# A change to a kernel

A Trainium2 kernel in Tile. Each change is traced through the code before it is run; then its result is given, and at the end why.

## The inputs

From the reference program:

~~~python
D_MODEL = 1024
BATCH = 1
SEQ = 512
DEPTH = 2
N_A = DEPTH // 2
N_B = DEPTH - N_A
POOL_WINDOWS = (2, 4, 8, 16)
N_POOL_GROUPS = len(POOL_WINDOWS)
GROUP_CH = D_MODEL // N_POOL_GROUPS
HEAD_DIM = 64
N_Q_HEADS = D_MODEL // HEAD_DIM
N_KV_HEADS = 4
Q_PER_KV = N_Q_HEADS // N_KV_HEADS
WINDOW = 128
BLOCK = 128
ROPE_THETA = 10000.0
ATTN_SCALE = 1.0 / math.sqrt(HEAD_DIM)
NEG_INF = -1e30
D_FF = 2816
CONV_WIDTH = 3
RMS_EPS = 1e-6
DEPTH_2 = 1
PLE_DIM = 256
M_HEADS = 4
M_HEAD_DIM = 128
M_WIDTH = M_HEADS * M_HEAD_DIM
M_CHUNK = 64
A_HEADS = 8
A_KV_GROUPS = 2
A_HEAD_DIM = 64
A_WIDTH = A_HEADS * A_HEAD_DIM
KV_WIDTH = A_KV_GROUPS * A_HEAD_DIM
CMP_BLOCK = 32
CMP_STRIDE = 16
CMP_HIDDEN = 128
SEL_BLOCK = 64
N_SELECT = 16
WINDOW_2 = 512
A_Q_BLOCK = 32
ALIBI_MAX = 8.0
MIX_WIDTH = M_WIDTH + A_WIDTH
IN_WIDTH = 4 * M_WIDTH + 2 * M_HEADS + A_WIDTH + 6 * KV_WIDTH + 3 * A_HEADS
D_FF_2 = 2048
EPS = 1e-6
NEG = -1e30
BIG = 1e30
_drawn_inputs = setup_inputs
def setup_inputs(seed=0):
    out = dict(first_inputs(seed))
    for name, value in second_inputs(seed + 1).items():
        if name != "x":
            out[name + "_2"] = value
    return out
def setup_inputs(seed=0):
    import zlib
    import numpy as np
    out = dict(_drawn_inputs(seed))
    spreads = {}
    factors = {'ffn_conv_b': 3.301,
     'ln1_g_2': 3.012,
     'mlstm_norm_g_2': 6.759,
     'cmp_pos_k_2': 8.0,
     'cmp_pos_v_2': 27.941,
     'cmp_k_w1_2': 3.596,
     'cmp_k_w2_2': 3.654,
     'ln2_g_2': 3.13,
     'conv_b_2': 8.0,
     'ple_norm_g_2': 64.0}
    for name, (base, spread) in spreads.items():
        noise = np.random.default_rng([zlib.crc32(name.encode()), seed]).standard_normal(out[name].shape)
        drawn = base * np.exp(spread * noise) if base else spread * noise
        out[name] = __import__('jax').numpy.asarray(drawn.astype(out[name].dtype))
    for name, factor in factors.items():
        out[name] = (out[name] * factor).astype(out[name].dtype)
    return out
~~~

## The kernel

This version passes the check below. Parts that the changes do not touch are left out, as marked.

~~~python
import math
import numpy as np
import concourse.bass as bass
import concourse.tile as tile
from concourse import mybir
F32 = mybir.dt.float32
F32R = mybir.dt.float32r
I32 = mybir.dt.int32
AF = mybir.ActivationFunctionType
OP = mybir.AluOpType
AX = mybir.AxisListType
P, T, D = 128, 512, 1024
KD = D // P
PARTS = ((0, 7), (7, 14), (14, 22))
NF = 22
NEG = -1e30
EPS = 1e-6
HALVES = ((0, 256), (256, 512))
def _kt(w, cols, k0=0, k1=None):
    k = w.shape[0] // P
    return w.reshape(k, P, -1)[k0:k1][:, :, cols].transpose(1, 0, 2).reshape(P, -1)
def _sl(a, n):
    return np.arange(a, a + n)
_VECS = {}
_NV = 0
def _v(name, n):
    global _NV
    _VECS[name] = _NV
    _NV += n
for _n in ("mix_pre0", "mix_post0", "mix_pre1", "mix_post1", "ffn_pre0", "ffn_post0", "ffn_pre1", "ffn_post1",
           "kv_norm", "pool_scale", "ln1", "ln2", "ple", "final"):
    _v(_n, KD)
for _l in (0, 1):
    for _t in range(3):
        _v(f"cw{_l}{_t}", 2 * NF)
    _v(f"cb{_l}", 2 * NF)
for _t in range(3):
    _v(f"cw2{_t}", 16)
_v("cb2", 16)
_v("mn", 4)
_v("mgb", 1)
for _n in ("pek0", "pek1", "pev0", "pev1"):
    _v(_n, 16)
_CC = {}
_NC = 0
def _c(name, n):
    global _NC
    _CC[name] = _NC
    _NC += n
_c("ident", 128)
_c("invf", 1)
_c("sgn", 1)
_c("rowvalid", 1)
_NC_SMALL = _NC
_c("mask2", 512)
_c("sel", 512)
_c("dist", 512)
_c("sident", 1024)
_c("biasc", 1024)
_c("band", 2560)
def _consts():
    c = np.zeros((P, _NC), np.float32)
    p = np.arange(P)
    put = lambda n, a: c.__setitem__((slice(None), slice(_CC[n], _CC[n] + a.shape[1])), a)
# ... lines 65 to 71 stand in the diff
        rel = p[None] - p[:, None]
        inside = (rel >= 0) & (rel < w)
        band[:, g, 0] = inside / w - np.eye(P)
        band[:, g, 1] = band[:, g, 3] = (rel + P < w) / w
        first = inside / np.minimum(p + 1, w)[None] - np.eye(P)
        hi = ((first.astype(np.float32).view(np.int32) + 0x800) & ~0xFFF).view(np.float32)
        band[:, g, 2], band[:, 4, g] = hi, first - hi
    put("band", band.reshape(P, 2560))
    rel = 128 + p[:, None] - np.arange(256)[None]
    m = np.where((rel >= 0) & (rel < 128), 0.0, NEG)
    put("mask2", np.concatenate([m, m], 1))
    sel = np.zeros((P, 512))
    for h in range(4):
        sel[h, h * 128:(h + 1) * 128] = 1.0
    put("sel", sel)
    dd = np.arange(512)[None] - 384 - p[:, None]
    put("dist", np.where(dd <= 0, dd, NEG))
    sl = np.exp2(-np.arange(1, 9, dtype=np.float64))
    put("sident", np.concatenate([s * np.eye(P) for s in sl], 1))
    b = np.full((P, 4, 8, 32), NEG)
    n = np.arange(31)
    for i in range(4):
        d = (128 * i + p[:, None]) - (16 * n[None] + 31)
        for h in range(8):
            b[:, i, h, :31] = np.where(d >= 0, -sl[h] * d, NEG)
    put("biasc", b.reshape(P, 1024))
    return c
def _layout(i):
    g = {k: np.asarray(v) for k, v in i.items()}
    f = np.float32
    vec = np.zeros((P, _NV), f)
    def put(name, a):
        a = a.reshape(-1, P).T
        vec[:, _VECS[name]:_VECS[name] + a.shape[1]] = a
    for l in (0, 1):
        put(f"mix_pre{l}", g["mix_pre_g"][l])
        put(f"mix_post{l}", g["mix_post_g"][l])
        put(f"ffn_pre{l}", g["ffn_pre_g"][l])
        put(f"ffn_post{l}", g["ffn_post_g"][l])
        for t in range(3):
            put(f"cw{l}{t}", g["ffn_conv_w"][l, t])
        put(f"cb{l}", g["ffn_conv_b"][l])
    put("kv_norm", g["kv_norm_g"])
    put("pool_scale", g["pool_scale"][0])
    put("ln1", g["ln1_g_2"][0])
    put("ln2", g["ln2_g_2"][0])
    put("ple", g["ple_norm_g_2"][0])
    put("final", g["final_g_2"])
    for t in range(3):
        put(f"cw2{t}", g["conv_w_2"][0, t])
    put("cb2", g["conv_b_2"][0])
    put("mn", g["mlstm_norm_g_2"][0])
    vec[0:4, _VECS["mgb"]] = g["mlstm_gate_bias_2"][0, :4]
    vec[32:36, _VECS["mgb"]] = g["mlstm_gate_bias_2"][0, 4:]
    for n, s in (("pek", "cmp_pos_k_2"), ("pev", "cmp_pos_v_2")):
        pe = g[s][0].reshape(16, 2, 64)
        for v in (0, 1):
            a = pe[:, ::-1] if v else pe
            vec[:, _VECS[f"{n}{v}"]:_VECS[f"{n}{v}"] + 16] = a.reshape(16, P).T
    o = {"vec": vec, "cst": _consts()}
    o["sinks"] = g["sinks"][0:1].reshape(1, 16)
    o["pos"] = g["positions"].reshape(1, T)
    o["xt"] = g["x"][0].reshape(4, P, D)
    o["xT"] = g["x"][0].T
    o["pT"] = g["p_2"][0, 0].T
    w = g["w_ple_proj_2"][0]
    o["wpp"] = np.stack([np.concatenate([_kt(w, _sl(128 * (4 * c + j), 128)) for j in range(4)], 1) for c in range(2)])
    w = g["pool_w"][0]
    o["wpool"] = np.stack([np.concatenate([_kt(w[2 * c + q], _sl(128 * j, 128)) for q in range(2) for j in range(2)], 1)
                           for c in range(2)])
    for l in (0, 1):
        w = g["ffn_w_in"][l]
        o[f"wup{l}"] = np.stack([_kt(w, _sl(128 * (j + NF * s), 128)) for j in range(NF) for s in (0, 1)])
        w = g["ffn_w_out"][l]
        for n, (a, b) in enumerate(PARTS):
            o[f"wdn{l}{n}"] = np.stack([_kt(w, _sl(128 * j, 128), a, b) for j in range(KD)])
    w = g["w_kv"]
    o["wkvk"] = np.stack([_kt(w, _sl(128 * j, 128)) for j in range(2)])
    o["wkvv"] = np.stack([_kt(w, _sl(256, 256), 4 * c, 4 * c + 4) for c in range(2)])
    perm = np.concatenate([np.concatenate([_sl(64 * (4 * (2 * kp + b) + q), 64) for b in (0, 1)])
                           for kp in (0, 1) for q in range(4)])
    w = g["w_q"][0]
    o["wq"] = np.stack([_kt(w, perm[128 * j:128 * j + 128]) for j in range(8)])
    w = g["w_o"][0][perm]
    half2 = lambda w: np.stack([np.concatenate([_kt(w, _sl(128 * (2 * c + j), 128), 4 * h, 4 * h + 4) for j in (0, 1)], 1)
                                for h in (0, 1) for c in range(4)])
    o["wo"] = half2(w)
    w = g["w_in_2"][0]
    zg = np.zeros((D, P), f)
    zg[:, 0:4] = w[:, 2048:2052]
    zg[:, 32:36] = w[:, 2052:2056]
    zg[:, 64:88] = w[:, 3336:3360]
    o["wzg"] = _kt(zg, _sl(0, 128))[None]
    o["wzm"] = np.stack([_kt(w, _sl(c + 128 * h, 128)) for c in (0, 512, 1536) for h in range(4)])
    o["wzmv"] = np.stack([_kt(w, _sl(1024, 512), 2 * c, 2 * c + 2) for c in range(4)])
    aperm = np.concatenate([np.concatenate([_sl(64 * (4 * b + r), 64) for b in (0, 1)]) for r in range(4)])
    o["wzc"] = np.stack([_kt(w, _sl(c, 128)) for c in (2568, 2696, 2824, 3080)])
    o["wzav"] = np.stack([_kt(w, np.concatenate([_sl(2952, 128), _sl(3208, 128)]), 4 * c, 4 * c + 4) for c in range(2)])
    o["wzaq"] = np.stack([_kt(w, 2056 + aperm[128 * r:128 * r + 128]) for r in range(4)])
    o["wc1"] = np.stack([_kt(g[n][0], _sl(0, 128), 8 * c, 8 * c + 8) for n in ("cmp_k_w1_2", "cmp_v_w1_2")
                         for c in range(2)])
    k2, v2 = g["cmp_k_w2_2"][0], g["cmp_v_w2_2"][0]
    o["wc2"] = np.concatenate([k2, k2, v2], 1)[None]
    w = g["w_out_2"][0]
    w = np.concatenate([w[:512], w[512 + aperm]], 0)
    o["wout"] = half2(w)
    w = g["w_up_2"][0]
    o["wup2"] = np.stack([_kt(w, _sl(128 * j + 2048 * s, 128)) for j in range(16) for s in (0, 1)])
    w = g["w_down_2"][0]
    o["wdn2"] = np.stack([_kt(w, _sl(128 * j, 128), 8 * h, 8 * h + 8) for h in (0, 1) for j in range(8)])
    w = g["w_ple_gate_2"][0]
    o["wgate"] = np.stack([_kt(w, _sl(128 * j, 128)) for j in range(8)])
    return {k: np.ascontiguousarray(v) for k, v in o.items()}
NT = 64
RING = 6
SIDE = {mybir.EngineType.Activation, mybir.EngineType.DVE, mybir.EngineType.Pool, mybir.EngineType.PE}
LONG = "p0pSvuuwpuupwuusuSwu"
POOL = "wDw0pwSpwXuvuuusuuwSuuw"
SQ_LAG = 2
TAIL = 4
_E = mybir.EngineType
ENG = {"noPE": {_E.Activation, _E.DVE, _E.Pool}, "AD": {_E.Activation, _E.DVE}}
MODE = {"*": None, "embed": "noPE", "pool": "noPE"}
# ... lines 195 to 200 stand in the diff
           ("avc", 0), ("nd", 3), ("aks", 0), ("c1k", 0), ("akw", 0), ("c1k", 1), ("fac", 0), ("aq", 0), ("c1v", 0),
           ("fin", 0), ("aq", 1), ("c1v", 1), ("aq", 2), ("c2", 0), ("aq", 3), ("av", 0)]
M_COLS = {"zq": 0, "zk": 1, "zo": 2}
Z_COLS = {"akc": 0, "avc": 1, "aks": 2, "akw": 3}
FULL = slice(0, T)
class Kernel:
    def __init__(self, tc, a, outT):
        self.tc, self.nc, self.a, self.outT = tc, tc.nc, a, outT
    def t(self, name, dt=F32):
        return self.tp.tile([P, T], dt, tag="t", name=name)
    def tr(self, name):
        return self.t(name, F32R)
    def bank(self, name, tag="mm"):
        return self.pp.tile([P, T], F32, tag=tag, name=name, bufs=self.pbufs[tag])
    def small(self, name, n=16):
        return self.cp.tile([P, n], F32, name=name, tag=f"small{n}", bufs=8)
    def col(self, name, j=0):
        o = _VECS[name] + j
        return self.vec[:, o:o + 1]
    def cst(self, name, n, j=0):
        o = _CC[name] + j
        return self.cs[:, o:o + n]
    def const_r(self, name, n=512, lo=0):
        d = self.tr(f"{name}{lo}")
        self.nc.gpsimd.dma_start(d[:, :n], self.a["cst"][:, _CC[name] + lo:_CC[name] + lo + n])
        return d
    def hi(self, hi, src, scale=None):
        if scale is None:
            self.nc.scalar.activation(hi, src, AF.Copy)
        else:
            self.nc.scalar.activation(hi, src, AF.Copy, scale=scale)
    def lo(self, lo, src, hi, scale=None, eng=None):
        nc = self.nc
        if scale is None:
            (eng or nc.vector).tensor_sub(lo, src, hi.bitcast(F32))
        else:
            nc.vector.scalar_tensor_tensor(lo, src, scale, hi.bitcast(F32), op0=OP.mult, op1=OP.subtract)
    def split(self, hi, lo, src, scale=None):
        self.hi(hi, src, scale)
        self.lo(lo, src, hi, scale)
    def later(self, fn):
        self.queue.append(fn)
    def flush(self):
        q, self.queue = self.queue, []
        for fn in q:
            fn()
    def plan(self):
        a, w = self.a, []
        def add(name, rows=None, gain=None, per=KD):
            n, _, f = a[name].shape
            for r in (range(n) if rows is None else rows):
                w.append((a[name][r], f, gain and (gain, r * per if per < KD else 0, per)))
        def ffn(l):
            done = 0
            for n, (_, b) in enumerate(PARTS):
                upto = min(2 * b + 2, 2 * NF)
                add(f"wup{l}", range(done, upto))
                add(f"wdn{l}{n}")
                done = upto
        add("wpp", range(0, 1))
        add("wpool")
        add("wpp", range(1, 2))
        ffn(0)
        add("wkvk", [0], "kv_norm")
        add("wq", range(0, 3), "mix_pre1")
# ... lines 266 to 273 left out
        for n, i in M_ORDER:
            if n in ("c1k", "c1v"):
                add("wc1", [i + 2 * (n == "c1v")])
            elif n == "c2":
                add("wc2")
            elif n == "av":
                add("wzav")
            elif n == "aq":
                add("wzaq", [i])
            elif n in Z_COLS:
                add("wzc", [Z_COLS[n]])
            elif n in M_COLS:
# ... lines 286 to 294 left out
        self.W, self.wi, self.wdma, self.wsplit, self.gained = w, 0, [], [], 0
        self.queue, self.hb = [], {}
    def fetch(self, n):
        while len(self.wdma) < min(n, len(self.W)):
            i = len(self.wdma)
            ap, f, _ = self.W[i]
# ... lines 301 to 303 left out
    def gains(self):
        while self.gained < min(len(self.wdma), len(self.wsplit) + 2):
            i = self.gained
            _, f, gain = self.W[i]
# ... lines 308 to 313 left out
    def prep(self, n, pool=None):
        while len(self.wsplit) < min(n, len(self.W)):
# ... lines 316 to 318 left out
            f = self.W[i][1]
# ... lines 320 to 339 left out
        mm(ps, wh, ah, start=start, stop=False)
        mm(ps, wh, al, start=False, stop=False)
        mm(ps, wl, ah, start=False, stop=stop)
    def gemm(self, ps, ws, act, k0=0, r=(0, T), hooks=None):
        k, n = k0, sum(q for _, _, q in ws)
        for hi, lo, q in ws:
# ... lines 346 to 352 left out
    def group_k(self, head, k, r=(0, T)):
        s = slice(*r)
        for ps, (hi, lo), act in head:
# ... lines 356 to 383 left out
    def boundary(self, gpost, f, acc, tail, product, evac, target, step, order, extra=None):
# ... lines 385 to 387 left out
        def products(h, tiles):
            s = slice(*HALVES[h])
            for o in tiles:
                ps = self.half_bank(o - tail[0])
                product(ps, o, HALVES[h])
# ... lines 393 to 449 left out
        with self.tc.manual_schedule(engines=SIDE):
            products(0, tail)
            wi = self.wi
            for c in order:
# ... lines 454 to 457 left out
                elif c in "wv" and len(self.wsplit) < wi + RING:
                    self.prep(len(self.wsplit) + 1, c == "w")
                elif c == "S":
                    spreads(0 if 0 not in spread else 1)
                elif c in "DX":
                    extra[c]()
                elif c in "0s":
                    stats(0 if c == "0" else 1)
                elif c == "u":
# ... lines 467 to 504 left out
              tc.tile_pool(name="ps", bufs=1, space=bass.MemoryType.PSUM) as pp):
# ... lines 506 to 520 left out
    def setup(self):
# ... lines 522 to 558 left out
        for i in range(4):
            u = cp.tile([P, 2 + T], F32, name=f"u{i}")
# ... lines 561 to 563 left out
    def embed(self):
        nc = self.nc
        self.pd = self.dp.tile([KD, P, T], F32, name="pd")
# ... lines 567 to 580 left out
        hi, lo = self.w(ahead=0)
# ... lines 582 to 616 left out
    def pool_layer(self):
# ... lines 618 to 638 left out
        for c in range(KD):
# ... lines 640 to 643 left out
            elif c == 3:
# ... lines 645 to 647 left out
            elif c == 5:
                self.normed_split(3)
        ws = [self.w(ahead=0), self.w(ahead=0)]
        def product(ps, o, r):
            hi, lo = ws[o // 4]
            q = slice(256 * (o % 4), 256 * (o % 4) + 256)
            self.gemm(ps, [(hi[:, q], lo[:, q], 2)], act, 2 * (o // 2), r)
# ... lines 655 to 659 left out
        self.boundary("mix_post0", f, acc, list(range(KD)), product, evac, self.ffn_targets("ffn_pre0"), self.ffn_step,
# ... lines 661 to 665 left out
    def head_step(self, h, k):
        r = HALVES[h]
        if h == 0 and k == 0:
            self.heads = [(self.bank(f"hd{c}"), self.w(ahead=0)) for c in range(3)]
# ... lines 670 to 679 left out
    def conv_in(self, ps, names, bias, j):
# ... lines 681 to 685 left out
        nc.scalar.activation(c, u[:, 2:], AF.Identity, scale=self.col(names + "2", j), bias=self.col(bias, j))
        return u, c
    def conv_out(self, uc, names, j):
        nc = self.nc
        u, c = uc
        nc.vector.scalar_tensor_tensor(c, u[:, 1:1 + T], self.col(names + "1", j), c, op0=OP.mult, op1=OP.add)
        nc.vector.scalar_tensor_tensor(c, u[:, 0:T], self.col(names + "0", j), c, op0=OP.mult, op1=OP.add)
        return c
    def up_pair(self, j, banks, l, hid):
        nc = self.nc
        names, bias = f"cw{l}", f"cb{l}"
        st = {}
        def product():
            ps = self.bank("up")
            hi, lo = self.w()
            hooks = self.hooks.pop(0) if self.hooks else None
            self.gemm(ps, [(hi, lo, KD)], self.A, hooks=hooks)
            self.flush()
            return ps
# ... lines 705 to 719 left out
        if banks is None:
            gate(product())
            val(product())
# ... lines 723 to 725 left out
    def up_first(self, l, hid):
# ... lines 727 to 730 left out
        for _ in range(2):
# ... lines 732 to 739 left out
    def ffn(self, l, make_targets, step, side=None):
# ... lines 741 to 763 left out
            self.up_pair(j, None, l, hid)
        self.flush()
        a, b = PARTS[-1]
        acc = self.t("acc")
        ws = {}
        def product(ps, o, r):
            if o not in ws:
                ws[o] = self.w(ahead=2 if o == KD - 1 else SPLIT)
            hi, lo = ws[o]
            self.gemm(ps, [(hi, lo, b - a)], hid, a, r)
        def evac(o, ps, s):
            nc.vector.tensor_add(f[o][:, s], f[o][:, s], ps)
        for o in range(KD - TAIL):
            ps = self.bank("dn")
            product(ps, o, (0, T))
            self.flush()
            evac(o, ps, FULL)
            self.square_acc(acc, f[o], FULL, o == 0)
        self.boundary(f"ffn_post{l}", f, acc, list(range(KD - TAIL, KD)), product, evac, make_targets(), step, LONG)
    def swa_targets(self):
        self.A = [], []
        self.xd = self.dp.tile([KD, P, T], F32, name="xd")
        self.head = []
        return None, self.A
    def swa_step(self, h, k):
        self.head_step(h, k)
    def restore(self):
        self.x = []
        for k in range(KD):
            x = self.t(f"xr{k}")
            self.nc.sync.dma_start(x, self.xd[k])
            self.x.append(x)
    def rope_tables(self):
        nc = self.nc
        self.hi(self.identr, self.ident)
        pi = self.tp.tile([P, T], I32, tag="t", name="posi")
        nc.gpsimd.dma_start(pi, bass.AP(tensor=self.a["pos"].tensor, offset=self.a["pos"].offset, ap=[[0, P], [1, T]]))
        ang, k, r = self.t("ang"), self.t("kk"), self.t("rr")
        nc.vector.tensor_copy(ang, pi)
        nc.vector.tensor_scalar(ang, ang, self.cst("invf", 1), None, op0=OP.mult)
        magic = 1.5 * 2.0 ** 23
        nc.vector.tensor_scalar(k, ang, 1.0 / (2 * math.pi), magic, op0=OP.mult, op1=OP.add)
        nc.vector.tensor_scalar(k, k, magic, None, op0=OP.subtract)
        rest, src = 2 * math.pi, ang
        for i in range(4):
            if i < 3:
                e = 2.0 ** (math.floor(math.log2(rest)) - 7)
                c = math.floor(rest / e) * e
            else:
                c = float(np.float32(rest))
            nc.vector.scalar_tensor_tensor(r, k, -c, src, op0=OP.mult, op1=OP.add)
            rest, src = rest - c, r
        pi_f = 3.1415925
        def wrap(v):
            nc.vector.tensor_scalar(k, v, math.pi, -2 * math.pi, op0=OP.is_gt, op1=OP.mult)
            nc.vector.tensor_add(v, v, k)
            nc.vector.tensor_scalar(k, v, -math.pi, 2 * math.pi, op0=OP.is_lt, op1=OP.mult)
            nc.vector.tensor_add(v, v, k)
        wrap(r)
        nc.vector.tensor_scalar(ang, r, math.pi / 2, None, op0=OP.add)
        wrap(ang)
        for v in (r, ang):
            nc.vector.tensor_scalar(v, v, pi_f, -pi_f, op0=OP.min, op1=OP.max)
        sin, cos = self.t("sin"), self.t("cos")
        nc.scalar.activation(sin, r, AF.Sin)
# ... lines 829 to 845 stand in the diff
        for b in (0, 1):
            q = self.tr(f"{name}s{b}")
            self.hi(q[h[b], :], o[h[b], :], scale)
            out.append(q)
        for b in (0, 1):
            self.lo(out[b][h[1 - b], :], o[h[b], :], out[b][h[b], :], scale)
        return out
    def doubled(self, o, name):
        out = []
        h = slice(0, 64), slice(64, 128)
        for b in (0, 1):
            hi, lo = self.tr(f"{name}hh{b}"), self.tr(f"{name}ll{b}")
            self.hi(hi[h[b], :], o[h[b], :])
            self.hi(hi[h[1 - b], :], o[h[b], :])
            self.lo(lo[h[b], :], o[h[b], :], hi[h[b], :])
            self.lo(lo[h[1 - b], :], o[h[b], :], hi[h[b], :])
            out.append((hi, lo))
        return out
    def values(self, act, rcol, ws, i, name, stacked):
        nc = self.nc
        ps = self.bank("v")
        s = slice(128 * i, 128 * i + 128)
        for k in range(KD):
            hi, lo = ws[k // 4]
            c = slice(256 * (k % 4), 256 * (k % 4) + 256)
            self.mm3(ps[:, :256], act[0][k][:, s], act[1][k][:, s], hi[:, c], lo[:, c], k == 0, k == KD - 1)
            if self.hooks and k in self.hooks[0]:
                self.hooks[0][k]()
        if self.hooks:
            self.hooks.pop(0)
        return ps
    def values_out(self, ps, rcol, name, stacked):
        nc = self.nc
        if stacked:
            v = self.tr(name)
            pv = ps[:, :256].rearrange("p (k d) -> p k d", d=64)
            vv = v.rearrange("p (k c) -> p k c", c=128)
            self.hi(vv[:, :, 0:64], pv, rcol)
            self.lo(vv[:, :, 64:128], pv, vv[:, :, 0:64], rcol)
            return v
        hi, lo = self.tr(f"{name}h"), self.tr(f"{name}l")
        nc.gpsimd.memset(hi.bitcast(F32), 0.0)
        nc.gpsimd.memset(lo.bitcast(F32), 0.0)
        pv = ps[:, :256].rearrange("p (k b d) -> p k b d", b=2, d=64)
        hv = hi.rearrange("p (k b c) -> p k b c", b=2, c=128)
        lv = lo.rearrange("p (k b c) -> p k b c", b=2, c=128)
        for b in (0, 1):
            c = slice(64 * b, 64 * b + 64)
            self.hi(hv[:, :, b, c], pv[:, :, b, :], rcol)
            self.lo(lv[:, :, b, c], pv[:, :, b, :], hv[:, :, b, c], rcol)
        return hi, lo
    def swa(self):
        nc, a = self.nc, self.a
        sink = self.sink
        for k in range(KD):
            nc.sync.dma_start(self.xd[k], self.x[k])
        self.x = None
        mask = self.const_r("mask2")
        V, kk, Q = [], [None] * 4, [None] * KD
        o = ([None] * KD, [None] * KD)
        f, wch = [None] * KD, {}
        jobs = [(kp, n, b) for kp in range(2) for n in range(4) for b in range(2)]
        prob, pt, obank, sts, sv = {}, {}, {}, {}, {}
        wv = []
        def values(i):
# ... lines 911 to 920 left out
        def finished(which, ro, sw):
            nc.vector.tensor_add(ro, ro, sw)
            n, j = which
            if n == "q":
                Q[j] = self.stacked(ro, f"q{j}", 0.125)
            else:
                kk[2 * j:2 * j + 2] = self.doubled(ro, f"k{j}")
        def first_key(n):
            return 128 if n == 0 else 0
        def scores(job):
            kp, n, b = job
            k0 = first_key(n)
            kh, kl = kk[2 * kp + b]
            ks = slice(128 * n - 128 + k0, 128 * n + 128)
            qs = slice(128 * n, 128 * n + 128)
            sv[job] = []
            for pr in range(2):
                s = self.bank("s")
                v = s.rearrange("p (g k) -> p g k", g=2)
                nc.tensor.matmul(v[:, :, k0:], self.identr, mask.rearrange("p (g k) -> p g k", g=2)[:, :, k0:],
                                 start=True, stop=False)
                for gi in range(2):
                    q = Q[4 * kp + 2 * pr + gi][b][:, qs]
                    nc.tensor.matmul(v[:, gi, k0:], q, kh[:, ks], start=False, stop=False)
                    nc.tensor.matmul(v[:, gi, k0:], q, kl[:, ks], start=False, stop=gi == 1)
                sv[job].append(v)
        def maxima(job):
            kp, n, b = job
            k0 = first_key(n)
            st = sts[job] = self.small("sm", 32)
            hc = 4 * (2 * kp + b)
            for pr in range(2):
                nc.vector.tensor_reduce(st[:, 2 * pr:2 * pr + 2], sv[job][pr][:, :, k0:], axis=AX.X, op=OP.max,
                                        negate=True)
            nc.vector.tensor_tensor(st[:, 4:8], st[:, 0:4], sink[:, 16 + hc:20 + hc], op=OP.min)
            nc.vector.tensor_add(st[:, 12:16], sink[:, hc:hc + 4], st[:, 4:8])
        def exps(job):
            kp, n, b = job
            k0 = first_key(n)
            st = sts[job]
            prob[job] = []
            for pr in range(2):
                p = self.t("prob")
                pv = p.rearrange("p (g k) -> p g k", g=2)
                for gi in range(2):
                    g = 2 * pr + gi
                    nc.scalar.activation(pv[:, gi, k0:], sv[job][pr][:, gi, k0:], AF.Exp, bias=st[:, 4 + g:5 + g],
                                         accum_out=st[:, 8 + g:9 + g])
                prob[job].append(pv)
            nc.scalar.activation(st[:, 12:16], st[:, 12:16], AF.Exp)
            del sv[job]
        def scale(job):
            kp, n, b = job
            k0 = first_key(n)
            st = sts.pop(job)
            nc.vector.tensor_add(st[:, 16:20], st[:, 12:16], st[:, 8:12])
            nc.vector.reciprocal(st[:, 20:24], st[:, 16:20])
            for g in range(4):
                pv = prob[job][g // 2][:, g % 2, k0:]
                (nc.gpsimd if g >= SWA_DVE else nc.vector).tensor_scalar(pv, pv, st[:, 20 + g:21 + g], None, op0=OP.mult)
        def transposes(job):
            kp, n, b = job
            pt[job] = []
            for kb in range(1 if n == 0 else 0, 2):
                ps = self.bank("pt")
                for g in range(4):
                    nc.tensor.transpose(ps[:, 128 * g:128 * g + 128], prob[job][g // 2][:, g % 2, 128 * kb:128 * kb + 128],
                                        self.ident)
                pt[job].append((kb, ps, self.tr("pth"), self.tr("ptl")))
            del prob[job]
        def halves(job):
            for kb, ps, hi, lo in pt[job]:
                self.hi(hi, ps)
            for kb, ps, hi, lo in pt[job]:
                self.lo(lo, ps, hi)
        def weighted(job):
            kp, n, b = job
            if b == 0:
                obank[kp, n] = self.bank("o", "st")
            ps = obank[kp, n]
            c = slice(128 * (2 * kp + b), 128 * (2 * kp + b) + 128)
            for kb, _, hi, lo in pt[job]:
                vh, vl = V[n - 1 + kb]
                self.mm3(ps, vh[:, c], vl[:, c], hi, lo, b == 0 and kb == pt[job][0][0], b == 1 and kb == 1)
            del pt[job]
        def heads_out(job):
            kp, n, _ = job
            ps = obank.pop((kp, n))
            s = slice(128 * n, 128 * n + 128)
            for g in range(4):
                j = 4 * kp + g
                if n == 0:
                    o[0][j], o[1][j] = self.tr(f"oh{j}"), self.tr(f"ol{j}")
                self.hi(o[0][j][:, s], ps[:, 128 * g:128 * g + 128])
            for g in range(4):
                j = 4 * kp + g
                self.lo(o[1][j][:, s], ps[:, 128 * g:128 * g + 128], o[0][j][:, s])
        def wo_half(ps, j, half, r=(0, T)):
            hi, lo = wch[4 * half + j // 2]
            q = slice(512 * (j % 2), 512 * (j % 2) + 512)
            self.gemm(ps, [(hi[:, q], lo[:, q], 4)], o, 4 * half, r)
        def wo_first(j):
            if j % 2 == 0:
                wch[j // 2] = self.w()
            ps = self.bank("wo")
            wo_half(ps, j, 0)
            return ps
        def wo_out(j, ps):
            f[j] = self.t(f"f{j}")
            self.hi(f[j], ps)
# ... lines 1031 to 1074 stand in the diff
                    elif t == "o":
# ... lines 1076 to 1100 stand in the diff
        self.A = None
        acc = self.t("acc")
        def product(ps, j, r):
            if 4 + j // 2 not in wch:
                wch[4 + j // 2] = self.w(ahead=2 if j >= KD - 2 else SPLIT)
            wo_half(ps, j, 1, r)
        def evac(j, ps, s):
            nc.vector.tensor_add(f[j][:, s], f[j][:, s], ps)
        self.boundary("mix_post1", f, acc, list(range(KD)), product, evac, self.ffn_targets("ffn_pre1"), self.ffn_step,
                      LONG)
    def z_targets(self):
        self.A = [], []
        self.head = []
        return "ln1", self.A
    def z_step(self, h, k):
        if h == 0 and k == 0:
            self.hg = self.bank("hg"), self.w(ahead=0)
            self.wmv = [self.w(ahead=0), self.w(ahead=0)]
            self.mv = [self.bank(f"mv{i}") for i in range(4)]
        if h == 0 and k == 4:
            self.wmv += [self.w(ahead=0), self.w(ahead=0)]
        r = HALVES[h]
        self.group_k([(self.hg[0][:, r[0]:r[1]], self.hg[1], self.A)], k, r)
        hi, lo = self.wmv[k // 2]
        c = slice(512 * (k % 2), 512 * (k % 2) + 512)
        for i in range(r[0] // 128, r[1] // 128):
            s = slice(128 * i, 128 * i + 128)
            self.mm3(self.mv[i], self.A[0][k][:, s], self.A[1][k][:, s], hi[:, c], lo[:, c], k == 0, k == KD - 1)
        if h and k == KD - 1:
            self.zg = self.t("zg")
            self.hi(self.zg, self.hg[0])
    def feat(self, hooks=None):
        ps = self.bank("z")
        hi, lo = self.w()
        self.gemm(ps, [(hi, lo, KD)], self.A, hooks=hooks)
        self.flush()
        return ps
    def feat_out(self, ps, scale=None):
        nc = self.nc
        o = self.t("z32")
        if scale is None:
            nc.vector.tensor_mul(o, ps, self.rpre)
        else:
            nc.vector.scalar_tensor_tensor(o, ps, scale, self.rpre, op0=OP.mult, op1=OP.mult)
        return o
    def feat_split(self, ps, name, scale=None):
        o = self.feat_out(ps, scale)
        hi, lo = self.tr(f"{name}h"), self.tr(f"{name}l")
        self.hi(hi, o)
        self.later(lambda: self.lo(lo, o, hi))
        return hi, lo
    def mixers(self):
        nc, a = self.nc, self.a
        c = self.mls = {}
        c["q"], c["k"], c["o"], c["W"], c["num"] = {}, {}, {}, {}, {}
        c["den"] = self.cp.tile([P, 4, 4], F32, name="den")
        c["sum"] = self.cp.tile([P, 4, 4], F32, name="sum")
        self.sel = self.t("sel")
        nc.gpsimd.dma_start(self.sel, a["cst"][:, _CC["sel"]:_CC["sel"] + 512])
        self.O = ([None] * KD, [None] * KD)
        self.q, self.kk = [], {}
        banks = {}
        banks["zq", 0] = self.feat({4: self.pre_b})
        self.gate_rows = [None]
        hooks = None
# ... lines 1166 to 1177 left out
        other = {
            "S": self.mlstm_scores, "nd": self.mlstm_sums, "fac": self.mlstm_factors, "fin": self.mlstm_out,
# ... lines 1180 to 1184 left out
        for n, i in M_ORDER:
            if n in other:
                other[n](i)
# ... lines 1188 to 1191 left out
    def mlstm_gates(self):
# ... lines 1193 to 1197 left out
        f0, l, F, av, nM, em, on = (self.t(n) for n in ("f0", "lg", "F", "av", "nM", "em", "on"))
# ... lines 1199 to 1202 left out
        nc.scalar.activation(l[r, :], l[r, :], AF.Exp, scale=-1.0)
# ... lines 1204 to 1206 left out
        for i in range(4):
# ... lines 1208 to 1211 left out
            if i == 0:
                nc.vector.tensor_sub(f0[r, :], f0[r, :], l[r, :])
                nc.vector.tensor_tensor_scan(F[r, :], on[r, :], f0[r, :], 0.0, op0=OP.mult, op1=OP.add)
                nc.vector.tensor_sub(av[r, :], zg[0:4, :], F[r, :])
                nc.vector.tensor_tensor_scan(nM[r, :], on[r, :], av[r, :], 0.0, op0=OP.mult, op1=OP.max)
                nc.vector.tensor_add(em[r, :], F[r, :], nM[r, :])
                nc.vector.tensor_scalar(nM[r, :], nM[r, :], -1.0, None, op0=OP.mult)
        nc.scalar.activation(em[r, :], em[r, :], AF.Exp, scale=-1.0)
# ... lines 1220 to 1231 left out
    def mlstm_scores(self, h):
# ... lines 1233 to 1240 left out
        W, Es, sbs = [], [], []
        for j in range(4):
            r = slice(128 * j, T)
            E = self.t("E")
            nc.scalar.activation(E[:, r], nb[:, r], AF.Exp, bias=self.atok[:, 4 * j + h:4 * j + h + 1])
            d = slice(128 * j, 128 * j + 128)
            nc.gpsimd.affine_select(E[:, d], E[:, d], pattern=[[1, 128]], base=0, channel_multiplier=-1,
# ... lines 1248 to 1250 left out
            Es.append(E)
            sbs.append(sb)
            W.append((self.tr("Wh"), self.tr("Wl"), r))
        for j in range(5):
            if j < 4:
                r = W[j][2]
                nc.vector.tensor_mul(Es[j][:, r], Es[j][:, r], sbs[j][:, r])
                self.hi(W[j][0][:, r], Es[j][:, r])
            if j:
                hi, lo, r = W[j - 1]
                self.lo(lo[:, r], Es[j - 1][:, r], hi[:, r])
        c["W"][h] = W
    def mlstm_sums(self, h):
        nc, c = self.nc, self.mls
        hs = slice(128 * h, 128 * h + 128)
        W = c["W"].pop(h)
        num, den = self.bank("num"), self.bank("den", "st")
        for j, (hi, lo, r) in enumerate(W):
            vh, vl = self.V[j]
            self.mm3(num[:, r], vh[:, hs], vl[:, hs], hi[:, r], lo[:, r], j == 0, j == 3)
        for i in range(4):
            t = slice(128 * i, 128 * i + 128)
            for j in range(i + 1):
                for n in range(2):
                    nc.tensor.matmul(den[:, 2 * i:2 * i + 2], W[j][n][:, t], self.onesr[:, 0:2], start=j == 0 and n == 0,
# ... lines 1276 to 1287 left out
    def mlstm_factors(self, _):
# ... lines 1289 to 1312 left out
    def mlstm_out(self, _):
        nc, c = self.nc, self.mls
        for h in range(4):
# ... lines 1316 to 1322 left out
            self.O[0][h], self.O[1][h] = hi, lo
# ... lines 1324 to 1344 left out
    def compress(self, which, part):
        nc, c = self.nc, self.mls
        Uh, Ul = c["U" + which]
        if part == 0:
            c["c1" + which] = self.bank("c1")
        ps = c["c1" + which]
        hi, lo = self.w()
# ... lines 1352 to 1357 left out
        if part:
            h = self.t("ch")
            nc.scalar.activation(h[:, :64], ps[:, :64], AF.Gelu_apprx_tanh)
            hr = c["h" + which] = self.tr("chr")
# ... lines 1362 to 1381 left out
        ps = self.values(self.A, None, self.avw, i, "av", True)
# ... lines 1383 to 1386 left out
    def nsa(self):
        nc = self.nc
        gates = self.gates
        for r in range(4):
            self.O[0][4 + r], self.O[1][4 + r] = self.tr(f"ah{r}"), self.tr(f"al{r}")
        jobs = []
        for i in range(4):
            jobs += [(i, 2, 0)] + [(i, br, b) for br in range(2) for b in range(2)]
# ... lines 1395 to 1397 left out
        def scores_parts(job):
# ... lines 1399 to 1406 left out
            def part(rs):
                s = self.bank("s")
                v = s[:, :n * len(rs)].rearrange("p (r k) -> p r k", k=n)
                for x, r in enumerate(rs):
# ... lines 1411 to 1413 left out
                    nc.tensor.matmul(v[:, x, :], sid, self.dist[:, 384 - 128 * i:T], start=True, stop=False)
# ... lines 1415 to 1424 left out
        def scale(job):
            i, br, b = job
            if br == 2:
                return
            st = sts.pop(job)
            nc.vector.reciprocal(st[:, 8:12], st[:, 4:8])
            g = gates[:, i, :].rearrange("p (b r c) -> p b c r", b=2, c=3)[:, b, 1 + br, :]
            nc.vector.tensor_mul(st[:, 8:12], st[:, 8:12], g)
            for r in range(4):
                (nc.gpsimd if r >= 2 else nc.vector).tensor_scalar(prob[job][r], prob[job][r], st[:, 8 + r:9 + r], None,
                                                                   op0=OP.mult)
# ... lines 1436 to 1504 left out
        def out_of(i, b):
# ... lines 1506 to 1512 left out
            if b == 1:
                s = slice(128 * i, 128 * i + 128)
                for r in range(4):
                    self.hi(self.O[0][4 + r][:, s], o32[i][:, 128 * r:128 * r + 128])
                for r in range(4):
                    self.lo(self.O[1][4 + r][:, s], o32[i][:, 128 * r:128 * r + 128], self.O[0][4 + r][:, s])
# ... lines 1519 to 1525 left out
        n = len(jobs)
        for i in range(n + 3):
            parts = [scores_parts(jobs[i]) if i < n else [], trans_parts(jobs[i - 2]) if 0 <= i - 2 < n else [],
                     pv_parts(jobs[i - 3]) if 0 <= i - 3 < n else []]
# ... lines 1530 to 1533 left out
            if i < n:
                scale(jobs[i])
# ... lines 1536 to 1539 left out
    def out_half(self, ps, j, half):
        hi, lo = self.wch[4 * half + j // 2]
        q = slice(512 * (j % 2), 512 * (j % 2) + 512)
        self.gemm(ps, [(hi[:, q], lo[:, q], 4)], self.O, 4 * half)
# ... lines 1544 to 1551 left out
    def soft_head(self):
        self.flush()
        self.head = [(self.bank(f"hd{c}"), self.w(ahead=3 - c), self.A) for c in range(4)]
        for k in range(KD):
            self.group_k(self.head, k)
    def out_proj(self):
# ... lines 1558 to 1568 left out
        self.O = None
# ... lines 1570 to 1595 left out
    def gate_out(self):
# ... lines 1597 to 1603 left out
        ws = [self.w(ahead=2) for _ in range(KD)]
# ... lines 1605 to 1660 left out
def kernel(**inputs):
# ... lines 1662 to 1670 left out
    out = nc.dram_tensor("out_0_dram", (D, T), F32, kind="ExternalOutput").ap()
# ... lines 1672 to 1674 left out
    return np.ascontiguousarray(r.results[0]["out_0_dram"].T)[None]
~~~

## The check

Each version is built for the chip and then run in the instruction-level simulator with its race detector on. The run must end, and the outputs must be finite and agree with the reference within bounds. A version can fail by a data race, a semaphore race, a deadlock, NaN or inf, wrong values, a read of memory that it has not written, or a refusal by the build. The simulator fills memory that was never written with NaN and refuses most reads of bytes that still belong to an earlier tile. Tile gives a tile its slot at its first write; tiles of one tag take their slots in the order in which the code first writes them, while other ready work may be reordered; a deadlock over slots is found when the kernel is built.

## Change 1, to the kernel above

~~~diff
--- before.py
+++ after.py
@@ -65,7 +65,7 @@
     put("ident", np.eye(P))
     inv = (1.0 / (np.float32(10000.0) ** (np.arange(0, 64, 2, dtype=np.float32) / np.float32(64)))).astype(np.float32)
     put("invf", inv[p % 32][:, None])
-    put("sgn", np.where(p % 64 < 32, -1.0, 1.0)[:, None])
+    put("sgn", np.where(p % 64 < 32, 1.0, -1.0)[:, None])
     put("rowvalid", (p >= 31).astype(np.float32)[:, None])
     band = np.zeros((P, 5, 4, P))
     for g, w in enumerate((2, 4, 8, 16)):
@@ -195,6 +195,7 @@
 SPLIT, DMAS = 3, 5
 SWA_FILL = {0: [("v", 2)], 1: [("q", 4)], 2: [("v", 3)], 3: [("q", 5)], 4: [("q", 6)], 5: [("q", 7)],
             **{9 + j: [("o", j)] for j in range(8)}}
+SWA_ORDER = "TSOfHEMgFWR"
 SWA_DVE = 4
 M_ORDER = [("zq", 0), ("zk", 0), ("zq", 1), ("zk", 1), ("S", 0), ("zo", 0), ("zq", 2), ("nd", 0), ("zk", 2), ("S", 1),
            ("zo", 1), ("zq", 3), ("nd", 1), ("zk", 3), ("S", 2), ("zo", 2), ("akc", 0), ("nd", 2), ("S", 3), ("zo", 3),
@@ -829,17 +830,15 @@
         nc.scalar.activation(cos, ang, AF.Sin)
         nc.vector.tensor_scalar(sin, sin, self.cst("sgn", 1), None, op0=OP.mult)
         self.cos, self.sin = cos, sin
-    def swapped(self, ps):
-        sw = self.t("sw")
+    def turned(self, ps):
+        nc = self.nc
+        z, sw, o = self.t("z32"), self.t("sw"), self.t("ro")
+        self.hi(z, ps)
         for q in range(4):
-            z = q ^ 1
-            self.hi(sw[32 * q:32 * q + 32, :], ps[32 * z:32 * z + 32, :])
-        return sw
-    def turned(self, ps, sw):
-        o = self.t("ro")
-        self.nc.vector.tensor_mul(o, ps, self.cos)
-        self.nc.gpsimd.tensor_mul(sw, sw, self.sin)
-        return o
+            i = slice(32 * q, 32 * q + 32)
+            nc.gpsimd.tensor_mul(sw[32 * (q ^ 1):32 * (q ^ 1) + 32, :], z[i, :], self.sin[i, :])
+        nc.vector.tensor_mul(o, z, self.cos)
+        return o, sw
     def stacked(self, o, name, scale=None):
         out = []
         h = slice(0, 64), slice(64, 128)
@@ -1031,44 +1030,27 @@
         with self.tc.manual_schedule(engines=SIDE):
             nc.vector.tensor_scalar(sink[:, 16:32], sink[:, 0:16], -1.0, None, op0=OP.mult)
             hd = [h[0] for h in self.head]
-            sw = [self.swapped(hd[0])]
             self.hooks = [{6: self.pre_b}]
             v0 = values(0)
-            sw.append(self.swapped(hd[1]))
             nc.vector.tensor_mul(self.cos, self.cos, self.rpre)
             nc.vector.tensor_mul(self.sin, self.sin, self.rpre)
             hd.append(rows(1))
-            ro = [self.turned(hd[i], sw[i]) for i in (0, 1)]
-            sw.append(self.swapped(hd[2]))
-            ro.append(self.turned(hd[2], sw[2]))
+            r = [self.turned(hd[i]) for i in range(4)]
             v1 = values(1)
-            finished(("k", 0), ro[0], sw[0])
-            finished(("q", 0), ro[1], sw[1])
-            sw.append(self.swapped(hd[3]))
-            ro.append(self.turned(hd[3], sw[3]))
+            finished(("k", 0), *r[0])
+            finished(("q", 0), *r[1])
             k1 = rows(1)
-            finished(("q", 1), ro[2], sw[2])
-            sw.append(self.swapped(hd[4]))
-            ro.append(self.turned(hd[4], sw[4]))
-            finished(("q", 2), ro[3], sw[3])
+            finished(("q", 1), *r[2])
+            r.append(self.turned(hd[4]))
+            finished(("q", 2), *r[3])
             values_out(0, v0)
-            finished(("q", 3), ro[4], sw[4])
+            finished(("q", 3), *r[4])
             fill = dict(SWA_FILL)
             out = [(-1, ("k", 1), k1), (-1, ("v", 1), v1)]
-            turn = []
+            st = {"turn": [], "out": out, "new": []}
             n = len(jobs)
-            for i in range(n + 1):
-                if i >= 3 and i % 2:
-                    heads_out(jobs[i - 2])
-                if i < n:
-                    scores(jobs[i])
-                    maxima(jobs[i])
-                if i:
-                    transposes(jobs[i - 1])
-                    halves(jobs[i - 1])
-                if i < n:
-                    exps(jobs[i])
-                new = []
+            def product(i):
+                st["new"] = []
                 for t, j in fill.get(i, ()):
                     if t == "v":
                         ps = values(j)
@@ -1076,25 +1058,35 @@
                         ps = wo_first(j)
                     else:
                         ps = rows(2 if j < 4 else SPLIT)
-                    new.append((i, (t, j), ps))
-                for which, r, w in turn:
-                    finished(which, r, w)
-                turn = []
-                for _, which, ps in out:
+                    st["new"].append((i, (t, j), ps))
+            def product_out(i):
+                for _, which, ps in st["out"]:
                     if which[0] == "v":
                         values_out(which[1], ps)
                     elif which[0] == "o":
                         wo_out(which[1], ps)
                     else:
-                        w = self.swapped(ps)
-                        turn.append((which, self.turned(ps, w), w))
-                out = new
-                if i < n:
-                    scale(jobs[i])
-                if i:
-                    weighted(jobs[i - 1])
+                        st["turn"].append((which, *self.turned(ps)))
+                st["out"] = []
+            def turn(i):
+                for x in st["turn"]:
+                    finished(*x)
+                st["turn"] = []
+            ops = {"S": (1, scores), "M": (1, maxima), "T": (-1, transposes), "H": (-1, halves), "E": (0, exps),
+                   "R": (0, scale), "W": (-1, weighted), "O": (-2, heads_out)}
+            other = {"F": product, "f": product_out, "g": turn}
+            for c in "SM":
+                ops[c][1](jobs[0])
+            for i in range(n + 1):
+                for c in SWA_ORDER:
+                    if c in other:
+                        other[c](i)
+                    elif 0 <= i + ops[c][0] < n and (c != "O" or i % 2):
+                        ops[c][1](jobs[i + ops[c][0]])
+                st["out"] += st["new"]
                 if i == n - 4:
                     self.restore()
+            out = st["out"]
             for _, (_, j), ps in out:
                 wo_out(j, ps)
             heads_out(jobs[-1])
~~~

### Trace

1. Hunks in order.
 - `_consts`: `sgn` flips, now +1 where `p % 64 < 32`.
 - New string `SWA_ORDER = "TSOfHEMgFWR"`.
 - `swapped` goes. `turned(ps)` writes three "t" tiles: `z32` (ACT, from PSUM), `sw` (four Pool multiplies), `ro` (DVE).
 - `swa` prologue: four heads are turned in a row, then `hd[4]`.
 - Job loop: rewritten as closures `product`, `product_out`, `turn` and a table of offsets. "mm" banks, the "st" bank, `small32` and "t" slots are used in a new order.

2. Sign of the rotation. Old: row group q received `ps[q^1]*sin[q]*sgn_old[q]`, with sgn_old -1 for even q. New: `sw[32 * (q ^ 1)...] = z[i] * self.sin[i]`, so destination group 0 gets `z[1]*sin[1]` with sgn_new(1) = -1, and group 1 gets `z[0]*sin[0]` with +1. Both match the old signs. The magnitude of sin depends on `inv[p % 32]`, so groups q and q^1 hold equal magnitudes. The printed reader of `sgn` is `rope_tables` only. Closed by `put("invf", inv[p % 32][:, None])`.

3. Is the factor `rpre` still in both terms? `self.cos` and `self.sin` are multiplied by `self.rpre` before the list `r = [self.turned(hd[i]) for i in range(4)]`. `pre_b` runs as hook 6 of `values(0)`, before those multiplies. `z` is raw and each term takes the factor once, as before.

4. Operands of `turned`. ACT reads PSUM and writes SBUF, which is legal. Pool reads `z` and `sin`, both SBUF and both starting at 32q, and writes SBUF at 32(q^1). Pool no longer faces any PSUM, which the Trainium skill forbids in its PSUM page. Does a Pool output starting in another quadrant break something? The Trainium skill states that core k owns 16 partitions for ordinary compute, but gives no rule that refuses a shifted output. This is a residual doubt, not a shown fault. `sw` is written in all four groups for q = 0..3, so the DVE add in `finished` reads no unwritten row. Its wait is a cross-engine one that Tile emits.

5. Prologue indices. `hd` starts with the entries of `self.head` and gains `rows(1)`. Part of `head_step` is left out, yet the old code also read `hd[4]`, with exactly one append, so the head holds four entries and `hd[0..3]` exist. The PE order `values(0)`, `rows(1)`, `values(1)`, `rows(1)` is kept, so weights come off the ring in the planned order. `finished` gets k0, q0, q1, q2, q3 from `r[0..4]`.

6. Prologue banks. Four head banks, v0 and q3 make six before the first `turned`, the same six as before. `hi(z, ps)` now frees each head bank on ACT without reading `rpre`; it still stands behind `pre_b`'s copy into `rpre` on ACT, but `pre_b` runs inside `values(0)`, so `values(1)` can only wait for something already able to run.

7. Loop by hand, n = 16.
 - Before the loop: scores(0), maxima(0).
 - i = 0: T, H, W have index -1 and are skipped; S does scores(1); f takes k1 and v1; E exps(0); M maxima(1); g finishes k1; F issues v2; R scale(0).
 - i = 1: transposes(0), scores(2), f stores v2, halves(0), exps(1), maxima(2), F issues q4, weighted(0), scale(1).
 - i = 15: scores(16) and maxima(16) fail the `< n` test; heads_out(13).
 - i = 16: transposes(15), f emits o6, halves(15), F issues o7, weighted(15); heads_out is skipped because i is even.
 - After: `out` holds o7, then `heads_out(jobs[-1])`. Every job gets each stage once.

8. Are scores, now one job early, ahead of their keys or queries? Job 8 (kp = 1) is scored at i = 7 and needs Q[4..7] and kk[2]. Jobs 0..7 need Q[0..3], from the prologue. Closed by `5: [("q", 7)]` and `turn` in the same trip as `product_out`.

9. V and o. Weighted(2), n = 1, runs at i = 3; V[1] is stored at i = 0. Weighted(4) at i = 5 needs V[2], stored at i = 1. Weighted(6) at i = 7 needs V[3], stored at i = 3. `wo_first(0)` at i = 9 reads o[0..3] over all T; heads_out(7) runs at i = 9 under O, before F.

10. Dictionaries. `del sv[job]` comes in exps(i), after maxima(i) in trip i-1. `sts.pop` in R follows E. `prob[job]` is deleted by T in trip i+1, after R. Two or three `small32` tiles live against `bufs=8`. `product` is redefined only after the loop, and `other` holds the earlier function.

11. PSUM "mm": a middle trip holds two score banks, one product and two `pt`, then S wants two more: seven. `pbufs` is left out, so can a smaller pool lock? PE may stall in S, but f (ACT reads the product bank), H and E do not depend on scores(i+1). They free five banks. M is the first DVE op waiting on S, and it is written after H's `lo`. No cycle. The "st" bank: `obank` for an n opens at odd i under W, after O has read the previous one in that same trip.

12. "t" slots; `NT = 64` suggests the size, the pool line is left out. Taking 64, trip i = 5: A 16, mask 1, cos and sin 2, `rpre` at most 1, V 8, kk 8, Q0..Q5 12, o 8 = 56; prob(4) 2 = 58; z, sw, ro 61. H wants 4: z and prob(4) go, so 62. E adds 2 = 64. g: sw leaves, Q6 wants 2, making 65. Does Q6 wait for ever? The `pth`/`ptl` tiles leave with weighted(4), on PE after F. F (q7) needs A, a free bank and its weight. Weight preparation lines are left out, but `rows` is called with `SPLIT` = 3 ahead, so its weight should already be split. Neither F nor W needs Q6, so the wait ends. After q7's product the 16 A tiles leave.

13. Late trips: `restore` brings 8 tiles at i = 12 as before, when A, cos, sin and Q[0..3] are no longer read. No higher peak than trip 5 follows from the printed lines.

14. Weighing. Sign, order of producers and consumers, bank waits and slot waits all close. The riskiest new access is scores one trip early, closed by q7 finishing at i = 6 before job 8 is scored at i = 7. Next are the tight slot count of trip 5 and Pool's shifted output. The forecast is a pass.

Verdict before the run: it passes the check (chance of passing: 79 in 100).

### Result

The version passed the check.

## Why change 1 passed

A near version read memory that it had not written, or went out of bounds:

~~~text
RuntimeError: Attempt to read data for sbuf tensor oh0_4576 (id: 678) accessed memory that's potentially conflicting with
  - prob_4265 (line 211, 
~~~

From that version to this one:

~~~diff
--- before.py
+++ after.py
@@ -196,5 +196,5 @@
 SWA_FILL = {0: [("v", 2)], 1: [("q", 4)], 2: [("v", 3)], 3: [("q", 5)], 4: [("q", 6)], 5: [("q", 7)],
             **{9 + j: [("o", j)] for j in range(8)}}
-SWA_ORDER = "TSfHEMgFOWR"
+SWA_ORDER = "TSOfHEMgFWR"
 SWA_DVE = 4
 M_ORDER = [("zq", 0), ("zk", 0), ("zq", 1), ("zk", 1), ("S", 0), ("zo", 0), ("zq", 2), ("nd", 0), ("zk", 2), ("S", 1),
~~~

The riskiest placement is `O` before `F` in `SWA_ORDER = "TSOfHEMgFWR"`. At i = 9 `O` (offset -2) runs `heads_out(jobs[7])`, kp 0, n 3, which writes columns 384 to 511 of `o[0][0..3]` and `o[1][0..3]`. In the same trip `F` meets `("o", 0)` and calls `wo_first(0)`, whose `gemm` reads those tiles over all T. With `O` first, every column is written before the read.

The near version's `"TSfHEMgFOWR"` puts `F` ahead of `O`. At i = 9 only n = 0, 1, 2 had been written (trips 3, 5, 7), so 128 columns of `oh0` still held the slot's earlier tile. The message names `oh0_4576` against `prob_4265`; it does not name the reader, but the one line that differs moves `heads_out` behind `wo_first(0)`, the only printed reader of columns that `heads_out` has not yet written. A read written ahead of its producer carries no dependency on that producer for Tile to enforce.

The rule, that bytes still belonging to an earlier tile may not be read, is the checker's, shown by the message; the order comes from the code. In the kernel before the change, `if i >= 3 and i % 2: heads_out(jobs[i - 2])` opened the trip. Second-half reads are written after `heads_out(jobs[-1])`.

The trace in hindsight. The forecast was right. Step 9 decided it: "heads_out(7) runs at i = 9 under O, before F" is the very order that the near version breaks. On recounting, two wordings are false, and neither bears on the verdict. Step 4 says that Pool "no longer faces any PSUM", but the removed `self.nc.gpsimd.tensor_mul(sw, sw, self.sin)` already worked on SBUF tiles only; it is DVE that stopped reading PSUM in `turned`. Step 7 says "Every job gets each stage once", but `heads_out` runs only for the odd jobs, once for each pair (kp, n). Step 11 rested on an unprinted `pbufs`; step 12 on an assumed 64 slots, a guessed `rpre` tile and weight-preparation lines left out; step 5 inferred a four-entry head from the old code's use of `hd[4]`, because part of `head_step` is left out. The pass settles the slot and bank doubts of steps 11 and 12 for this build. Step 4's doubt about Pool writing 32 partitions away from its input is settled for the simulator only; on the chip it is not run.

To carry over. When a loop body is reordered by a table of stages, find the first trip in which a product reads all columns of a tile filled piecewise, and check that the stage writing the last piece stands before that product in the same trip.
